# A change to a kernel

A Trainium2 kernel in raw Bass. Each change is traced through the code before it is run; then its result is given, and at the end why.

## The inputs

From the reference program:

~~~python
D_MODEL = 1024
BATCH = 1
SEQ = 2048
DEPTH = 1
D_MIX = D_MODEL
HG_HEADS = 4
HG_DK = 128
HG_DV = 128
HG_WIDTH = HG_HEADS * HG_DV
HG_CHUNK = 64
AT_HEADS = 8
AT_HEAD_DIM = 64
AT_WIDTH = AT_HEADS * AT_HEAD_DIM
DILATED_PATTERNS = ((128, 1), (512, 4), (2048, 16))
ATT_BLOCK = 128
ROPE_THETA = 10000.0
NORM_EPS = 1e-6
IN_SPLITS = (HG_HEADS * HG_DK, HG_HEADS * HG_DK, HG_WIDTH, HG_WIDTH,
             AT_WIDTH, AT_WIDTH, AT_WIDTH, AT_WIDTH)
IN_COLS = sum(IN_SPLITS)
kernel_name = "hgrn2_dilated_attn_parallel_hybrid"
_drawn_inputs = setup_inputs
def setup_inputs(seed: int = 0) -> dict:
    key = jax.random.key(seed)
    ks = jax.random.split(key, 8)
    x = jax.random.normal(ks[0], (BATCH, SEQ, D_MODEL), jnp.float32)
    norm_w = 1.0 + 0.02 * jax.random.normal(ks[1], (DEPTH, D_MODEL), jnp.float32)
    w_in = jax.random.normal(ks[2], (DEPTH, D_MODEL, IN_COLS), jnp.float32) * D_MODEL ** -0.5
    hgrn_lb_logits = 0.5 * jax.random.normal(ks[3], (DEPTH + 1, HG_HEADS * HG_DK), jnp.float32)
    hg_norm_w = 1.0 + 0.02 * jax.random.normal(ks[4], (DEPTH, HG_HEADS * HG_DV), jnp.float32)
    w_out = jax.random.normal(ks[5], (DEPTH, D_MIX, D_MODEL), jnp.float32) * D_MIX ** -0.5
    final_norm_w = 1.0 + 0.02 * jax.random.normal(ks[6], (D_MODEL,), jnp.float32)
    return {"x": x, "norm_w": norm_w, "w_in": w_in, "hgrn_lb_logits": hgrn_lb_logits,
            "hg_norm_w": hg_norm_w, "w_out": w_out, "final_norm_w": final_norm_w}
def setup_inputs(seed=0):
    import zlib
    import numpy as np
    out = dict(_drawn_inputs(seed))
    spreads = {}
    factors = {'norm_w': 4.613, 'hgrn_lb_logits': 2.71, 'hg_norm_w': 7.514, 'final_norm_w': 2.738}
    for name, (base, spread) in spreads.items():
        noise = np.random.default_rng([zlib.crc32(name.encode()), seed]).standard_normal(out[name].shape)
        drawn = base * np.exp(spread * noise) if base else spread * noise
        out[name] = __import__('jax').numpy.asarray(drawn.astype(out[name].dtype))
    for name, factor in factors.items():
        out[name] = (out[name] * factor).astype(out[name].dtype)
    return out
~~~

## The kernel

This version passes the check below. Parts that the changes do not touch are left out, as marked.

~~~python
from contextlib import ExitStack
import numpy as np
import concourse.bass as bass
from concourse import mybir
F32 = mybir.dt.float32
F32R = mybir.dt.float32r
I32 = mybir.dt.int32
ALU = mybir.AluOpType
ACT = mybir.ActivationFunctionType
P = 128
SEQ, D = 2048, 1024
KT_N = D // P
TILES = SEQ // P
HG_UNITS, AT_UNITS = 4, 4
UNITS = HG_UNITS + AT_UNITS
GC = 256
PIECES = 4
OUT_GROUPS = D // GC
X_SLOTS = 4
MX_SLOTS = 4
BLOCKS = 4
BT = SEQ // BLOCKS
CH = BT // P
HD = 64
EPS = 1e-6
PARTS = 3
LEVELS = 5
FILLS = 14
MASKED = -1e30
ONE = 1
HG_STEPS = ([("P", 0), ("K", 0), ("L", 0), ("P", 1)] + [("T", t) for t in range(5)]
            + [("M", 0), ("K", 1), ("L", 1), ("P", 2), ("O", 0), ("T", 5), ("T", 6)]
            + [("M", 1), ("Z", 0), ("K", 2), ("L", 2), ("P", 3), ("O", 1), ("T", 7), ("T", 8)]
            + [("M", 2), ("Z", 1), ("K", 3), ("L", 3), ("T", 9), ("O", 2)] + [("T", t) for t in range(10, 15)]
            + [("M", 3), ("Z", 2), ("T", 15), ("O", 3), ("Z", 3)])
SPLIT_AT = {"prologue": (1, 4, 7, 10), "hgrn": (8, 10, 11, 13), "attention": (1, 4, 7, 10)}
def tiles_before(kind, b):
    return sum(k == "T" for k, _ in HG_STEPS[:HG_STEPS.index((kind, b))])
def blocks_before(kind, tile):
    return sum(k == kind for k, _ in HG_STEPS[:HG_STEPS.index(("T", tile))])
def attention_steps(with_next):
    steps = [("X", 0, 0), ("X", 1, 0), ("Y", 0, 0), ("X", 2, 0), ("Y", 1, 0), ("X", 3, 0), ("Y", 2, 0), ("X", 4, 0),
             ("Y", 3, 0)]
    steps = [(k, i, part) for k, i, _ in steps for part in (range(PARTS) if k == "X" else (0,))]
    nxt = 0
    for i in range(TILES + 2):
        if i + 5 < TILES:
            filler = [("X", i + 5, part) for part in range(PARTS)]
        elif with_next:
            filler = [("T", nxt, part) for part in range(PARTS)]
            nxt += 1
        else:
            filler = []
        if i < TILES:
            steps.append(("G", i, 0))
        steps += filler[0:1]
        closes = i >= 2 and (i - 2) % CH == CH - 1
        if closes:
            steps.append(("E", (i - 2) // CH, 0))
            steps.append(("C", (i - 2) // CH, 0))
            steps += filler[1:2]
        if 1 <= i <= TILES:
            steps.append(("F", i - 1, 0))
        if i < TILES:
            steps.append(("N", i, 0))
        if 1 <= i <= TILES:
            steps.append(("B", i - 1, 0))
        if not closes:
            steps += filler[1:2]
        if i + 4 < TILES:
            steps.append(("Y", i + 4, 0))
        if 1 <= i <= TILES:
            steps.append(("H", i - 1, 0))
        if i < TILES:
            steps.append(("R", i, 0))
        steps += filler[2:3]
        if 1 <= i <= TILES:
            steps.append(("W", i - 1, 0))
            if (i - 1) % CH == CH - 1:
                steps.append(("D", (i - 1) // CH, 0))
    if with_next:
        steps += [("T", t, part) for t in range(nxt, TILES) for part in range(PARTS)]
    return steps
def build(nc, x, w_groups, norm_w, gate_g, lb_logits, final_w, rope, near_mask, far_mask, tri_masks, out):
    vg_dram = nc.dram_tensor("values_gates", (UNITS, SEQ, GC), F32, kind="Internal").ap()
    mixed_dram = nc.dram_tensor("mixed", (SEQ, D), F32, kind="Internal").ap()
    stat_dram = nc.dram_tensor("far_stats", (AT_UNITS, BLOCKS, BT * 4), F32, kind="Internal").ap()
    with ExitStack() as ctx:
        def sb(name, shape, dt=F32):
            return ctx.enter_context(nc.sbuf_tensor(name, shape, dt))
        def sem(name):
            return ctx.enter_context(nc.semaphore(name))
        bank = [ctx.enter_context(nc.psum_tensor(f"bank{i}", [P, 512], F32)) for i in range(8)]
        u_hi = sb("u_hi", [P, KT_N, SEQ], F32R)
        u_lo = sb("u_lo", [P, KT_N, SEQ], F32R)
        w_hi = [sb(f"w_hi{s}", [P, KT_N, GC], F32R) for s in range(2)]
        w_lo = [sb(f"w_lo{s}", [P, KT_N, GC], F32R) for s in range(2)]
        stage = [sb(f"stage{s}", [P, 2, GC]) for s in range(2)]
        ident = sb("ident", [P, P])
        vg_tile = [sb(f"vg_tile{s}", [P, GC]) for s in range(2)]
        sg_tile = [sb(f"sg_tile{s}", [P, P]) for s in range(2)]
        nw = sb("nw", [P, KT_N])
        ROOM = 14000
        room = sb("room", [P, ROOM])
        class Room:
            def __init__(self):
                self.at = 0
            def take(self, *shape):
                n = int(np.prod(shape))
                a = room[:, self.at:self.at + n]
                self.at += n
                assert self.at <= ROOM, self.at
                if len(shape) == 2:
                    a = a.rearrange("p (a b) -> p a b", a=shape[0])
                elif len(shape) == 3:
                    a = a.rearrange("p (a b c) -> p a b c", a=shape[0], b=shape[1])
                return a
        r = Room()
        tri = r.take(3 * P).bitcast(I32).rearrange("p (m t) -> p m t", m=3)
        lb_all, omlb_all = r.take(HG_UNITS), r.take(HG_UNITS)
        lb, omlb = r.take(1), r.take(1)
        lb_in, lb_tmp = r.take(2, HG_UNITS), r.take(HG_UNITS)
        half_neg = r.take(16)
        g_all = r.take(HG_UNITS + 1, P)
        g_cur = r.take(P)
        qb, kb, fb, Ab, Rb, Vb = (r.take(BT) for _ in range(6))
        sgq, osq = r.take(BT), r.take(BT)
# ... lines 128 to 134 left out
        ms_o, rs_o = r.take(CH), r.take(CH)
        p = Room()
        p.at = r.at - 2 * CH * GC - 2 * CH
        xt = [p.take(D) for _ in range(2)]
        p2 = Room()
        p2.at = (3 * P + 2 * HG_UNITS + 2 + 3 * HG_UNITS + 16 + (HG_UNITS + 1) * P + P)
        xn = [p2.take(D) for _ in range(2)]
        xsq = p2.take(D)
        un = [p2.take(KT_N, P) for _ in range(2)]
        xt += [p2.take(D) for _ in range(2)]
        ss, rstd = p2.take(TILES), p2.take(TILES)
        assert p2.at <= r.at - 2 * CH * GC - 2 * CH
        a = Room()
        kT, far_v = a.take(SEQ), a.take(TILES, P)
        near_v = a.take(8, P)
        qT = [a.take(BT) for _ in range(2)]
        p_near, p_far = a.take(2, 2 * P), a.take(2, BT)
        pT = [a.take(4, P) for _ in range(3)]
        oT_near, oT_far = a.take(BT), a.take(BT)
        gate, comb = a.take(CH, P), a.take(CH, P)
        rope_sb = a.take(TILES, 2, HD // 2)
        near_m, far_m = a.take(2 * P), a.take(BT)
        roped = [a.take(4, HD) for _ in range(2)]
        rtmp = a.take(4, HD)
        st_near = [a.take(CH, 4) for _ in range(2)]
        st_far = [a.take(CH, 4) for _ in range(2)]
        st_farn = [a.take(CH, 4) for _ in range(2)]
        top, ea, eb, den, rden, wa, wb, tsum = (a.take(CH, 2) for _ in range(8))
        o = Room()
        mx1, mx2 = o.take(D), o.take(D)
        xr = [o.take(D) for _ in range(3)]
        mx3 = o.take(D)
        xr.append(o.take(D))
        hh = [o.take(D) for _ in range(2)]
        hsq = o.take(D)
        fw = o.take(D)
        mx = [o.take(D), mx1, mx2, mx3]
        ms_f, rs_f, o_half = o.take(TILES), o.take(TILES), o.take(1)
        def strip(half, k):
            return [half[:, k, s * D:(s + 1) * D] for s in range(2)]
        mT_hi = [z.rearrange("p (k t) -> p k t", k=KT_N) for z in strip(u_hi, 4)]
        mT_lo = [z.rearrange("p (k t) -> p k t", k=KT_N) for z in strip(u_lo, 4)]
        wo_hi = w_hi + [u_hi[:, g, :].rearrange("p (k c) -> p k c", k=KT_N) for g in range(2)]
        wo_lo = w_lo + [u_lo[:, g, :].rearrange("p (k c) -> p k c", k=KT_N) for g in range(2)]
        const_ready, tri_landed, lb_landed = sem("const_ready"), sem("tri_landed"), sem("lb_landed")
        lb_step, lb_ready, g_landed = sem("lb_step"), sem("lb_ready"), sem("g_landed")
        x_landed0, x_landed1, xsq_done = sem("x_landed0"), sem("x_landed1"), sem("xsq_done")
        rstd_done, xn_done, xT_done = sem("rstd_done"), sem("xn_done"), sem("xT_done")
        un_done, uhi_done, ulo_done = sem("un_done"), sem("uhi_done"), sem("ulo_done")
        w_landed0, w_landed1, hi_done = sem("w_landed0"), sem("w_landed1"), sem("hi_done")
        lo_done, vz_ready, sig_done = sem("lo_done"), sem("vz_ready"), sem("sig_done")
        gate_done, gated, vg_stored0 = sem("gate_done"), sem("gated"), sem("vg_stored0")
        vg_stored1, q_ready, f_ready = sem("vg_stored1"), sem("q_ready"), sem("f_ready")
# ... lines 188 to 193 left out
        out_stored0, out_stored1, cur_ready = sem("out_stored0"), sem("out_stored1"), sem("cur_ready")
        passed_sp, passed_dve, passed_pool = sem("passed_sp"), sem("passed_dve"), sem("passed_pool")
        rs_half, dve_comb, exp_comb = sem("rs_half"), sem("dve_comb"), sem("exp_comb")
        dve_step, pool_step, qk_ready = sem("dve_step"), sem("pool_step"), sem("qk_ready")
        roped_done, yT_mm, yT_read = sem("roped_done"), sem("yT_mm"), sem("yT_read")
        s_ready, s_taken, e_done = sem("s_ready"), sem("s_taken"), sem("e_done")
# ... lines 200 to 209 left out
        rope_landed = sem("rope_landed")
# ... lines 211 to 220 left out
        def dst_of(group_slot, part):
            return (wo_hi if part == 0 else wo_lo)[group_slot]
        def out_pieces(i, with_next):
            if with_next or not TILES - 7 <= i < TILES - 1:
                return []
            return [(2 * UNITS + 1 + z // PIECES, z % PIECES) for z in range(2 * (i - TILES + 7), 2 * (i - TILES + 8))]
        INTER = 8
        def qk_bank(i):
            return bank[7] if i in (1, 3) else bank[0]
        def vz_bank(t, beside):
            return {"prologue": (bank[7], bank[0]), "hgrn": (bank[7], bank[4]),
                    "attention": (bank[0] if t < INTER else bank[1], bank[0])}[beside][t % 2]
# ... lines 233 to 235 left out
        def _(sp):
            def after(semaphore, value):
                sp.wait_ge(semaphore, value)
                if not isinstance(value, int):
                    sp.sem_inc(passed_sp, 1)
            def load_piece(n, i):
                if not (isinstance(n, int) and 4 * n + i < 2):
                    after(lo_done, n * 4 + (i - 1))
                sp.dma_start(stage[i % 2][:, :, :],
                             w_groups[bass.ds(n, 1), :, 2 * i:2 * i + 2, :].rearrange("a p k c -> (a p) k c"))\
                    .then_inc(w_landed[i % 2], 16)
            def phase1_store(U, t):
                after(gated, U * 16 + (t + 1))
                sp.dma_start(vg_dram[bass.ds(U, 1), t * P:(t + 1) * P, :].rearrange("a t c -> (a t) c"),
                             vg_tile[t % 2][:, :]).then_inc(vg_stored[t % 2], 16)
            for counted in (q_read, f_read, kt_read, st_ready, out_done0, out_done1, lev_ready, kt_mm,
                            u_mm, osq_done, rs_done, fk_ready, o_mm, out_stored0, out_stored1, s_ready,
                            pv_mm, pt_mm, yT_mm, stat_stored, comb_done, comb_stored):
                sp.sem_inc(counted, ONE)
            sp.dma_start(nw[:, :], norm_w).then_inc(const_ready, 16)
            def load_x(t):
                sp.dma_start(xt[t % X_SLOTS], x[t * P:(t + 1) * P, :]).then_inc(x_landed[t % X_SLOTS], 16)
            load_x(0)
            load_piece(0, 0)
            load_x(1)
            load_piece(0, 1)
            sp.dma_start(lb_in, lb_logits).then_inc(lb_landed, 16)
            sp.dma_start(g_all, gate_g).then_inc(g_landed, 16)
            load_x(2)
            load_piece(0, 2)
            load_x(3)
            load_piece(0, 3)
            sp.dma_start(tri, tri_masks).then_inc(tri_landed, 16)
            for step in range(TILES + 5):
                if step >= 5:
                    phase1_store(0, step - 5)
                if step - 3 in SPLIT_AT["prologue"]:
                    load_piece(1, SPLIT_AT["prologue"].index(step - 3))
                if step + X_SLOTS < TILES:
                    after(xn_done, step + 1)
                    load_x(step + X_SLOTS)
            with sp.Fori(0, HG_UNITS) as u:
                def load_vg(b):
                    if b == 0:
                        after(vg_stored[0], u * 128 + 128)
                        after(vg_stored[1], u * 128 + 128)
                    after(out_stored[b % 2], u * 32 + (16 * (b // 2) + ONE))
                    src = vg_dram[bass.ds(u, 1), b * BT:(b + 1) * BT, :]
                    sp.dma_start(vg_blk[b % 2], src.rearrange("a (c t) n -> (a t) c n", c=CH))\
                        .then_inc(vg_loaded[b % 2], 16)
                for kind, i in HG_STEPS:
# ... lines 287 to 294 left out
                    elif kind == "Z":
                        after((out_done0, out_done1)[i % 2], u * 2 + (i // 2 + 1 + ONE))
                        dst = mixed_dram[i * BT:(i + 1) * BT, bass.ds(u * P, P)]
                        sp.dma_start(dst.rearrange("(c t) n -> t c n", c=CH), vg_blk[i % 2][:, :, P:GC])\
                            .then_inc(out_stored[i % 2], 16)
                        if i < 2:
                            load_vg(i + 2)
                    elif kind == "T":
                        if i in SPLIT_AT["hgrn"]:
                            load_piece(2 * u + 3, SPLIT_AT["hgrn"].index(i))
                        phase1_store(u + 1, i)
            after(out_stored[0], HG_UNITS * 32 + ONE)
            after(out_stored[1], HG_UNITS * 32 + ONE)
            sp.dma_start(rope_sb, rope).then_inc(rope_landed, 16)
            sp.dma_start(near_m, near_mask).then_inc(tab_landed, 16)
            sp.dma_start(far_m, far_mask).then_inc(tab_landed, 16)
            def load_mixed(t):
                sp.dma_start(mx[t % MX_SLOTS], mixed_dram[t * P:(t + 1) * P, :]).then_inc(mx_landed[t % MX_SLOTS], 16)
            def load_residual(t):
                sp.dma_start(xr[t % MX_SLOTS], x[t * P:(t + 1) * P, :]).then_inc(xr_landed[t % MX_SLOTS], 16)
            def attention(v, with_next):
                U = v + HG_UNITS
                T0 = v * TILES
                def load_near(g):
                    if g >= 2:
                        after(pv_mm, T0 + (4 * (g - 1) + 1 + ONE))
                    src = vg_dram[bass.ds(U, 1), g * BT:(g + 1) * BT, 0:P]
                    sp.dma_start(near_v[:, (4 * g) % 8:(4 * g) % 8 + 4, :],
                                 src.rearrange("a (c t) n -> (a t) c n", c=CH)).then_inc(nv_landed[g % 2], 16)
                def load_gate(g):
                    after(comb_stored, v * 64 + (16 * g + ONE))
                    src = vg_dram[bass.ds(U, 1), g * BT:(g + 1) * BT, P:GC]
                    sp.dma_start(gate, src.rearrange("a (c t) n -> (a t) c n", c=CH)).then_inc(gate_landed, 16)
                after(vg_stored[0], U * 128 + 128)
                after(vg_stored[1], U * 128 + 128)
                after(pv_mm, T0 + ONE)
                load_near(0)
                for g in range(BLOCKS):
                    src = vg_dram[bass.ds(U, 1), g * BT:(g + 1) * BT, 0:P]
                    sp.dma_start(far_v[:, 4 * g:4 * g + 4, :],
                                 src.rearrange("a (i q) n -> (a i) q n", q=4)).then_inc(fv_landed, 16)
                load_near(1)
                load_gate(0)
                for kind, i, part in attention_steps(with_next):
# ... lines 339 to 360 left out
                    elif kind == "C":
                        after(comb_done, v * 4 + (i + 1 + ONE))
                        dst = mixed_dram[i * BT:(i + 1) * BT, bass.ds(U * P, P)]
                        sp.dma_start(dst.rearrange("(c t) n -> t c n", c=CH), gate).then_inc(comb_stored, 16)
                        if i + 1 < BLOCKS:
                            load_gate(i + 1)
                        elif not with_next:
                            for t in range(MX_SLOTS):
                                load_residual(t)
                            after(comb_stored, T0 * 4 + 64 + ONE)
                            sp.dma_start(fw, final_w).then_inc(tab_landed, 16)
                    elif kind == "F":
                        for n, q in out_pieces(i, with_next):
# ... lines 374 to 381 left out
            for t in range(MX_SLOTS, TILES):
# ... lines 383 to 388 left out
                if t >= MX_SLOTS:
                    z = t - MX_SLOTS
                    after(fin_done, z + 1)
                    sp.dma_start(out[z * P:(z + 1) * P, :], hh[z % 2]).then_inc(fin_stored[z % 2], 16)
            for t in range(TILES - MX_SLOTS, TILES):
                after(fin_done, t + 1)
                sp.dma_start(out[t * P:(t + 1) * P, :], hh[t % 2]).then_inc(fin_stored[t % 2], 16)
            after(fin_stored[0], TILES // 2 * 16)
            after(fin_stored[1], TILES // 2 * 16)
        @block.tensor
        def _(pe):
            def split_matmuls(dst, lhs_hi, lhs_lo, rhs_hi, rhs_lo, tiles=range(KT_N)):
                for k in tiles:
                    nc.tensor.matmul(dst, lhs_hi(k), rhs_hi(k), start=(k == 0), stop=False)
                    nc.tensor.matmul(dst, lhs_hi(k), rhs_lo(k), start=False, stop=False)
                    last = nc.tensor.matmul(dst, lhs_lo(k), rhs_hi(k), start=False, stop=(k == KT_N - 1))
                return last
            part_tiles = [range(0, 3), range(3, 6), range(6, KT_N)]
            def phase1_part(U, t, part):
                if part == 0:
                    if t == 0:
                        pe.wait_ge(lo_done, U * 8 + 4)
                        pe.wait_ge(roped_done, U * 16 - 16 * HG_UNITS)
                    elif t < INTER:
                        pe.wait_ge(sig_done, U * 16 + t)
                    elif t == INTER:
                        pe.wait_ge(s_taken, U * 64 - (64 * HG_UNITS - 4))
                    else:
                        pe.wait_ge(sig_done, U * 16 + (t - 1))
                sl = slice(t * P, (t + 1) * P)
                last = split_matmuls(vz_bank(t, "attention")[:, 0:GC],
# ... lines 420 to 423 left out
            def phase1_tile(U, t, beside):
                if t == 0:
                    pe.wait_ge(lo_done, U * 8 + 4)
                if t >= 2:
                    pe.wait_ge(sig_done, U * 16 + (t - 1))
                if beside == "hgrn" and t % 2:
                    pe.wait_ge(kt_read, U * 4 + (blocks_before("M", t) - BLOCKS + ONE))
                sl = slice(t * P, (t + 1) * P)
                last = split_matmuls(vz_bank(t, beside)[:, 0:GC],
                                     lambda k: u_hi[:, k, sl], lambda k: u_lo[:, k, sl],
                                     lambda k: w_hi[0][:, k, :], lambda k: w_lo[0][:, k, :])
                last.then_inc(vz_ready, 1)
            pe.wait_ge(const_ready, 16 + 1)
            pe.sem_inc(lev_mm, LEVELS)
            def x_transposes(t):
                pe.wait_ge(xn_done, t + 1)
                if t >= 2:
                    pe.wait_ge(un_done, t - 1)
                for k in range(KT_N):
                    last = nc.tensor.transpose(bank[1 + 2 * (t % 2) + k // 4][:, (k % 4) * P:(k % 4 + 1) * P],
                                               xn[t % 2][:, k * P:(k + 1) * P], ident[:, :])
                last.then_inc(xT_done, 1)
# ... lines 446 to 453 left out
            with pe.Fori(0, HG_UNITS) as u:
                for kind, b in HG_STEPS:
                    if kind == "P":
                        if b == 0:
                            pe.wait_ge(lo_done, u * 8 + 8)
                            pe.wait_ge(sig_done, u * 16 + 16)
                        sl = slice(b * BT, (b + 1) * BT)
                        pe.wait_ge(q_read, u * 4 + (b + ONE))
                        split_matmuls(bank[0][:, :], lambda k: w_hi[1][:, k, 0:P], lambda k: w_lo[1][:, k, 0:P],
                                      lambda k: u_hi[:, k, sl], lambda k: u_lo[:, k, sl]).then_inc(q_ready, 1)
                        pe.wait_ge(f_read, u * 4 + (b + ONE))
                        last = split_matmuls(bank[1][:, :], lambda k: w_hi[1][:, k, P:GC], lambda k: w_lo[1][:, k, P:GC],
                                             lambda k: u_hi[:, k, sl], lambda k: u_lo[:, k, sl])
                        last.then_inc(f_ready, 1)
                    elif kind == "M":
                        pe.wait_ge(lev_ready, u * 4 + (b + 1 + ONE))
                        pe.wait_ge(kt_read, u * 4 + (b + ONE))
                        pe.wait_ge(sig_done, u * 16 + (16 + tiles_before("M", b)))
                        for c in range(CH):
                            last = nc.tensor.transpose(bank[4][:, c * P:(c + 1) * P], kb[:, c * P:(c + 1) * P], ident[:, :])
                        last.then_inc(kt_mm, 1)
                        for l, (ka, qa) in enumerate(level_ops):
                            pe.wait_ge(lev_read, u * (4 * LEVELS) + (b * LEVELS + l + 1))
                            for c in range(CH):
                                if 0 < l < LEVELS - 1:
                                    later = qa[:, c * P:(c + 1) * P].rearrange("p (n s h) -> p n s h", s=2, h=4 << l)[:, :, 1, :]
                                    last = nc.tensor.matmul(bank[2 + l % 2][:, c * P // 2:(c + 1) * P // 2],
                                                            ka[:, c * P:(c + 1) * P], later, start=True, stop=True)
                                elif l == 0:
                                    last = nc.tensor.matmul(bank[2 + l % 2][:, c * P:(c + 1) * P], ka[:, c * P:(c + 1) * P],
# ... lines 484 to 508 left out
            def attention(v, with_next):
                U = v + HG_UNITS
                T0 = v * TILES
                for kind, i, part in attention_steps(with_next):
                    g, j = i // CH, i % CH
                    if kind == "X":
                        if i == 0 and part == 0:
                            pe.wait_ge(lo_done, U * 8 + 8)
                            pe.wait_ge(sig_done, U * 16 + 16)
                        elif part == 0 and i != 1:
                            pe.wait_ge(roped_done, T0 + (i if i >= 5 else i - 1))
# ... lines 520 to 535 left out
                    elif kind == "G":
                        pe.wait_ge(yT_read, T0 + min(max(4 * g + 4, i + 4), TILES))
                        q = qT[g % 2]
                        lo = P if i == 0 else 0
# ... lines 540 to 603 left out
            def mixed_transposes(t):
                pe.wait_ge(mx_landed[t % MX_SLOTS], 16 * (t // MX_SLOTS + 1))
                if t >= 2:
                    pe.wait_ge(mlo_done, t - 1)
                for k in range(KT_N):
                    last = nc.tensor.transpose(bank[1 + 2 * (t % 2) + k // 4][:, (k % 4) * P:(k % 4 + 1) * P],
                                               mx[t % MX_SLOTS][:, k * P:(k + 1) * P], ident[:, :])
                last.then_inc(mT_mm, 1)
# ... lines 612 to 625 left out
        def _(act):
            def split_hi(n, i, slot):
                act.wait_ge(w_landed[i % 2], n * 32 + 16 * (i // 2 + 1))
                nc.scalar.copy(dst_of(slot, 0)[:, 2 * i:2 * i + 2, :], stage[i % 2][:, :, :]).then_inc(hi_done, 1)
            def phase1_tile(U, t, beside):
                vz = vz_bank(t, beside)
                act.wait_ge(vz_ready, U * 16 + (t + 1))
                if not (isinstance(U, int) and U == 0 and t < 2):
                    act.wait_ge(vg_stored[t % 2], U * 128 + 16 * (t // 2))
                nc.scalar.copy(vg_tile[t % 2][:, :], vz[:, 0:GC])
                nc.scalar.activation(sg_tile[t % 2][:, :], vz[:, P:GC], ACT.Sigmoid).then_inc(sig_done, 1)
                if t in SPLIT_AT[beside]:
                    if beside == "attention":
                        act.wait_ge(qk_ready, U * 16 - 16 * HG_UNITS)
                    elif beside == "hgrn":
                        act.wait_ge(f_ready, U * 4)
                    split_hi(2 * U + 1, SPLIT_AT[beside].index(t), 1)
            act.wait_ge(lb_landed, 16)
            act.wait_ge(lb_step, 2)
            nc.scalar.activation(lb_in, lb_in, ACT.Exp).then_inc(lb_step, 1)
            for step in range(TILES + 4):
                if step < TILES:
                    act.wait_ge(x_landed[step % X_SLOTS], 16 * (step // X_SLOTS + 1))
                    if step >= 1:
                        act.wait_ge(xsq_done, step)
                    nc.scalar.activation(xsq, xt[step % X_SLOTS], ACT.Square,
                                         accum_out=ss[:, step:step + 1]).then_inc(xsq_done, 1)
                t = step - 2
                if 0 <= t < TILES:
                    act.wait_ge(un_done, t + 1)
                    nc.scalar.copy(u_hi[:, :, t * P:(t + 1) * P], un[t % 2]).then_inc(uhi_done, 1)
                if step < 3:
                    for i in ((0,), (1, 2), (3,))[step]:
                        split_hi(0, i, 0)
                if step >= 4:
                    phase1_tile(0, step - 4, "prologue")
            with act.Fori(0, HG_UNITS) as u:
                for kind, b in HG_STEPS:
                    if kind == "P":
                        if b == 0:
                            act.wait_ge(vz_ready, u * 16 + 16)
                            for i in (0, 1):
                                split_hi(2 * u + 2, i, 0)
                        act.wait_ge(q_ready, u * 4 + (b + 1))
                        act.wait_ge(q_read, u * 4 + (b + ONE))
                        nc.scalar.activation(sgq, bank[0][:, :], ACT.Sigmoid).then_inc(sq_done, 1)
                        if b == 0:
# ... lines 673 to 694 left out
            def attention(v, with_next):
                U = v + HG_UNITS
                T0 = v * TILES
                for kind, i, part in attention_steps(with_next):
# ... lines 699 to 743 left out
                    elif kind == "D":
                        g = i
                        act.wait_ge(dve_comb, v * 4 + (g + 1))
                        nc.scalar.activation(ea, ea, ACT.Exp)
                        nc.scalar.activation(eb, eb, ACT.Exp).then_inc(exp_comb, 1)
                    elif kind == "T" and part == PARTS - 1:
                        phase1_tile(U + 1, i, "attention")
# ... lines 751 to 753 left out
            for t in range(TILES + 2):
# ... lines 755 to 762 left out
                if t >= 2:
# ... lines 764 to 766 left out
                    nc.scalar.activation(hsq, hh[t % 2], ACT.Square, accum_out=ms_f[:, t - 2:t - 1]).then_inc(hsq_done, 1)
        @block.gpsimd
        def _(pool):
            def split_lo(n, i, slot):
                pool.wait_ge(hi_done, n * 4 + (i + 1))
                nc.gpsimd.tensor_tensor(dst_of(slot, 1)[:, 2 * i:2 * i + 2, :], stage[i % 2][:, :, :],
                                        dst_of(slot, 0)[:, 2 * i:2 * i + 2, :].bitcast(F32), ALU.subtract)\
                    .then_inc(lo_done, 1)
            def phase1_tile(U, t, beside):
                pool.wait_ge(sig_done, U * 16 + (t + 1))
                z = vg_tile[t % 2][:, P:GC]
                if beside == "attention":
                    nc.gpsimd.tensor_tensor(z, z, sg_tile[t % 2][:, :], ALU.mult).then_inc(gated, 1)
                else:
                    nc.gpsimd.tensor_tensor(z, z, sg_tile[t % 2][:, :], ALU.mult).then_inc(gate_done, 1)
                    pool.wait_ge(gate_done, U * 16 + (t + 1))
                    nc.gpsimd.tensor_tensor(z, z, g_cur, ALU.mult).then_inc(gated, 1)
                if t in SPLIT_AT[beside]:
                    split_lo(2 * U + 1, SPLIT_AT[beside].index(t), 1)
            nc.gpsimd.memset(ident[:, :], 0.0).then_inc(pool_step, 1)
            nc.gpsimd.memset(half_neg, -0.5).then_inc(pool_step, 1)
            pool.wait_ge(pool_step, 2)
            nc.gpsimd.affine_select(out=ident[:, :], in_=ident[:, :], compare_op=ALU.not_equal, fill=1.0,
                                    base=0, pattern=[[-1, P]], channel_multiplier=1).then_inc(const_ready, 1)
            pool.wait_ge(g_landed, 16)
            nc.gpsimd.tensor_copy(g_cur, g_all[:, 0, :]).then_inc(pool_step, 1)
            own = 3
            for step in range(TILES + 4):
                if step < TILES:
                    pool.wait_ge(xsq_done, step + 1)
                    nc.gpsimd.tensor_scalar(ss[:, step:step + 1], ss[:, step:step + 1], 1.0 / D, EPS,
                                            ALU.mult, ALU.add).then_inc(pool_step, 1)
                    own += 1
                    pool.wait_ge(pool_step, own)
                    nc.gpsimd.tensor_tensor(rstd[:, step:step + 1], ss[:, step:step + 1], half_neg[:, 0:1],
                                            ALU.pow).then_inc(rstd_done, 1)
                if step < 3:
                    for i in ((0,), (1, 2), (3,))[step]:
                        split_lo(0, i, 0)
                if step >= 4:
                    phase1_tile(0, step - 4, "prologue")
            pool.wait_ge(lb_ready, 1)
            with pool.Fori(0, HG_UNITS) as u:
                for kind, b in HG_STEPS:
                    if kind == "P":
                        if b == 0:
                            pool.wait_ge(fk_ready, u * 4 + ONE)
                            pool.wait_ge(gated, u * 16 + 16)
                            nc.gpsimd.tensor_copy(lb, lb_all[:, bass.ds(u, 1)])
                            nc.gpsimd.tensor_copy(omlb, omlb_all[:, bass.ds(u, 1)])
                            nc.gpsimd.tensor_copy(g_cur, g_all[:, bass.ds(u + 1, 1), :].rearrange("p a b -> p (a b)"))\
                                .then_inc(cur_ready, 1)
                            pool.wait_ge(cur_ready, u + 1)
                            for i in range(PIECES):
                                split_lo(2 * u + 2, i, 0)
                    elif kind == "K":
                        pool.wait_ge(f_read, u * 4 + (b + 1 + ONE))
                        pool.sem_inc(passed_pool, 1)
                        nc.gpsimd.tensor_scalar(fb, fb, omlb[:, 0:1], lb[:, 0:1], ALU.mult, ALU.add)
                        nc.gpsimd.tensor_scalar(kb, kb, omlb[:, 0:1], None, ALU.mult).then_inc(fk_ready, 1)
                    elif kind == "O":
                        pool.wait_ge(osq_done, u * 4 + (b + 1 + ONE))
                        if b % 2 == 0:
                            pool.wait_ge(out_done1, u * 2 + (b // 2 + ONE))
                        else:
                            pool.wait_ge(out_done0, u * 2 + (b + 1) // 2 + ONE)
                        pool.sem_inc(passed_pool, 1)
                        nc.gpsimd.tensor_scalar(rs_o, ms_o, 1.0 / P, EPS, ALU.mult, ALU.add).then_inc(rs_half, 1)
                        pool.wait_ge(rs_half, u * 4 + (b + 1))
                        nc.gpsimd.tensor_tensor(rs_o, rs_o, half_neg[:, 0:CH], ALU.pow).then_inc(rs_done, 1)
                    elif kind == "T":
                        phase1_tile(u + 1, b, "hgrn")
            def attention(v, with_next):
                U = v + HG_UNITS
                for kind, i, part in attention_steps(with_next):
                    if kind == "R" and i in (0, 3, 6, 9):
                        split_lo(2 * U + 2, i // 3, 0)
                    elif kind == "W":
                        for n, q in out_pieces(i, with_next):
                            split_lo(n, q, n - 2 * UNITS)
                    elif kind == "T" and part == PARTS - 1:
                        phase1_tile(U + 1, i, "attention")
            with pool.Fori(0, AT_UNITS - 1) as v:
                attention(v, True)
            attention(AT_UNITS - 1, False)
            pool.wait_ge(comb_stored, AT_UNITS * 64 + ONE)
            nc.gpsimd.memset(o_half, -0.5).then_inc(pool_step, 1)
            own += 1
            for t in range(TILES):
                pool.wait_ge(hsq_done, t + 1)
                nc.gpsimd.tensor_scalar(ms_f[:, t:t + 1], ms_f[:, t:t + 1], 1.0 / D, EPS, ALU.mult, ALU.add).then_inc(pool_step, 1)
                own += 1
                pool.wait_ge(pool_step, own)
                nc.gpsimd.tensor_tensor(rs_f[:, t:t + 1], ms_f[:, t:t + 1], o_half, ALU.pow).then_inc(frs_done, 1)
        @block.vector
        def _(dve):
            count = [0]
            def tick(ins):
                count[0] += 1
                ins.then_inc(dve_step, 1)
                return count[0]
            def settle(upto=None):
                dve.wait_ge(dve_step, upto or count[0])
            def restart():
                settle()
                dve.sem_clear(dve_step)
                count[0] = 0
            def tt(dst, a_, b_, op=ALU.mult):
                return nc.vector.tensor_tensor(dst, a_, b_, op)
            dve.wait_ge(lb_landed, 16)
            nc.vector.tensor_tensor(lb_tmp, lb_in[:, 0, :], lb_in[:, 1, :], ALU.max).then_inc(lb_step, 1)
            dve.wait_ge(lb_step, 1)
            nc.vector.tensor_tensor(lb_in, lb_in, lb_tmp[:, None, :].to_broadcast([P, 2, HG_UNITS]),
                                    ALU.subtract).then_inc(lb_step, 1)
            dve.wait_ge(lb_step, 3)
            tick(tt(lb_tmp, lb_in[:, 0, :], lb_in[:, 1, :], ALU.add))
            settle()
            tick(nc.vector.reciprocal(lb_tmp, lb_tmp))
            settle()
            tick(tt(lb_all, lb_in[:, 0, :], lb_tmp))
            settle()
            tick(nc.vector.tensor_scalar(lb_all, lb_all, 1e-6, 1.0 - 1e-6, ALU.max, ALU.min))
            settle()
            nc.vector.tensor_scalar(omlb_all, lb_all, -1.0, 1.0, ALU.mult, ALU.add).then_inc(lb_ready, 1)
            dve.wait_ge(const_ready, 17)
            for step in range(TILES + 2):
                t = step - 1
                if 0 <= t < TILES:
                    dve.wait_ge(xT_done, t + 1)
                    if t >= 2:
                        dve.wait_ge(ulo_done, t - 1)
                    for q in range(2):
                        last = tt(un[t % 2][:, 4 * q:4 * q + 4, :],
                                  bank[1 + 2 * (t % 2) + q][:, :].rearrange("p (k t) -> p k t", k=4),
                                  nw[:, 4 * q:4 * q + 4, None].to_broadcast([P, 4, P]))
                    last.then_inc(un_done, 1)
                if step < TILES:
                    dve.wait_ge(rstd_done, step + 1)
                    if step >= 2:
                        dve.wait_ge(xT_done, step - 1)
                    nc.vector.tensor_scalar(xn[step % 2], xt[step % X_SLOTS], rstd[:, step:step + 1], None,
                                            ALU.mult).then_inc(xn_done, 1)
                t = step - 2
                if t >= 0:
                    dve.wait_ge(uhi_done, t + 1)
                    tt(u_lo[:, :, t * P:(t + 1) * P], un[t % 2], u_hi[:, :, t * P:(t + 1) * P].bitcast(F32),
                       ALU.subtract).then_inc(ulo_done, 1)
            dve.wait_ge(ulo_done, TILES)
            tick(nc.vector.memset(st, 0.0))
            tick(nc.vector.memset(Rb, 1.0))
            dve.wait_ge(tri_landed, 16)
            dve.sem_inc(lev_read, 2)
            def halves(ap, h):
                v_ = ap.rearrange("p (n s h) -> p n s h", s=2, h=h)
                return v_[:, :, 0, :], v_[:, :, 1, :]
            def bc(t_ap, side, h):
                v_ = t_ap.rearrange("p (n s) -> p n s", s=2)[:, :, side]
                return v_[:, :, None].to_broadcast([P, v_.shape[1], h])
            restart()
            with dve.Fori(0, HG_UNITS) as u:
                for kind, b in HG_STEPS:
                    if kind == "P":
# ... lines 929 to 1045 left out
            dve.sem_inc(pt_read, 2)
            dve.wait_ge(rope_landed, 16)
            def attention(v, with_next):
                U = v + HG_UNITS
                T0 = v * TILES
                for kind, i, part in attention_steps(with_next):
# ... lines 1052 to 1128 left out
                    elif kind == "C":
# ... lines 1130 to 1135 left out
                        def v8(ap):
                            return ap.rearrange("p (n d) -> p n d", d=HD)
                        def w8(ap):
                            return ap.rearrange("p c h -> p (c h)")[:, :, None].to_broadcast([P, 2 * CH, HD])
# ... lines 1140 to 1144 left out
                        dve.wait_ge(pt_read, fill + 3)
                        tt(c4, v8(bank[6][:, :]), c4, ALU.add).then_inc(pt_read, 1)
                        dve.wait_ge(gate_landed, v * 64 + 16 * (g + 1))
                        dve.wait_ge(pt_read, fill + 4)
# ... lines 1149 to 1153 left out
            for t in range(TILES + 2):
# ... lines 1155 to 1171 left out
                if t >= 2:
# ... lines 1173 to 1176 left out
                    nc.vector.scalar_tensor_tensor(out=hh[z % 2], in0=hh[z % 2], scalar=rs_f[:, z:z + 1], in1=fw,
                                                   op0=ALU.mult, op1=ALU.mult).then_inc(fin_done, 1)
def constants():
    half = HD // 2
    inv = (np.float32(1.0) / np.power(np.float32(10000.0), np.arange(half, dtype=np.float32) / np.float32(half))).astype(np.float32)
    ang = (np.arange(SEQ, dtype=np.float32)[:, None] * inv[None, :]).astype(np.float32)
    rope = np.stack([np.cos(ang), np.sin(ang)], 1).astype(np.float32).reshape(TILES, P, 2, half)
    rope = np.ascontiguousarray(rope.transpose(1, 0, 2, 3))
# ... lines 1185 to 1187 left out
    step = qi + (CH - 1) * P - np.arange(BT)[None, :]
# ... lines 1189 to 1197 left out
def kernel(x, norm_w, w_in, hgrn_lb_logits, hg_norm_w, w_out, final_norm_w):
    import concourse.bacc as bacc
    from concourse.bass_utils import run_bass_kernel_spmd
    def tiles_of(w):
        return w.reshape(KT_N, P, GC).transpose(1, 0, 2)
# ... lines 1203 to 1213 left out
    rope, near, far, tri = constants()
# ... lines 1215 to 1225 left out
    args = [nc.dram_tensor(k, a.shape, mybir.dt.from_np(a.dtype), kind="ExternalInput").ap() for k, a in arrays.items()]
    out = nc.dram_tensor("out_0", (SEQ, D), F32, kind="ExternalOutput").ap()
# ... lines 1228 to 1231 left out
~~~

## The check

Each version is built for the chip and then run in the instruction-level simulator with its race detector on. The run must end, and the outputs must be finite and agree with the reference within bounds. A version can fail by a data race, a semaphore race, a deadlock, NaN or inf, wrong values, a read of memory that it has not written, or a refusal by the build. The simulator fills memory that was never written with NaN and refuses most reads of bytes that still belong to an earlier tile.

## Change 1, to the kernel above

~~~diff
--- before.py
+++ after.py
@@ -36,6 +36,8 @@
 SPLIT_AT = {"prologue": (1, 4, 7, 10), "hgrn": (8, 10, 11, 13), "attention": (1, 4, 7, 10)}
 def tiles_before(kind, b):
     return sum(k == "T" for k, _ in HG_STEPS[:HG_STEPS.index((kind, b))])
+def odd_before(kind, b):
+    return tiles_before(kind, b) // 2 * 2
 def blocks_before(kind, tile):
     return sum(k == kind for k, _ in HG_STEPS[:HG_STEPS.index(("T", tile))])
 def attention_steps(with_next):
@@ -100,7 +102,7 @@
         vg_tile = [sb(f"vg_tile{s}", [P, GC]) for s in range(2)]
         sg_tile = [sb(f"sg_tile{s}", [P, P]) for s in range(2)]
         nw = sb("nw", [P, KT_N])
-        ROOM = 14000
+        ROOM = 14160
         room = sb("room", [P, ROOM])
         class Room:
             def __init__(self):
@@ -144,6 +146,10 @@
         xt += [p2.take(D) for _ in range(2)]
         ss, rstd = p2.take(TILES), p2.take(TILES)
         assert p2.at <= r.at - 2 * CH * GC - 2 * CH
+        c = Room()
+        c.at = r.at
+        rope_at = r.at
+        rope_sb = c.take(TILES, 2, HD // 2)
         a = Room()
         kT, far_v = a.take(SEQ), a.take(TILES, P)
         near_v = a.take(8, P)
@@ -152,7 +158,6 @@
         pT = [a.take(4, P) for _ in range(3)]
         oT_near, oT_far = a.take(BT), a.take(BT)
         gate, comb = a.take(CH, P), a.take(CH, P)
-        rope_sb = a.take(TILES, 2, HD // 2)
         near_m, far_m = a.take(2 * P), a.take(BT)
         roped = [a.take(4, HD) for _ in range(2)]
         rtmp = a.take(4, HD)
@@ -160,6 +165,7 @@
         st_far = [a.take(CH, 4) for _ in range(2)]
         st_farn = [a.take(CH, 4) for _ in range(2)]
         top, ea, eb, den, rden, wa, wb, tsum = (a.take(CH, 2) for _ in range(8))
+        assert a.at <= rope_at
         o = Room()
         mx1, mx2 = o.take(D), o.take(D)
         xr = [o.take(D) for _ in range(3)]
@@ -168,7 +174,7 @@
         hh = [o.take(D) for _ in range(2)]
         hsq = o.take(D)
         fw = o.take(D)
-        mx = [o.take(D), mx1, mx2, mx3]
+        mx = [room[:, rope_at:rope_at + D], mx1, mx2, mx3]
         ms_f, rs_f, o_half = o.take(TILES), o.take(TILES), o.take(1)
         def strip(half, k):
             return [half[:, k, s * D:(s + 1) * D] for s in range(2)]
@@ -266,6 +272,7 @@
             load_x(3)
             load_piece(0, 3)
             sp.dma_start(tri, tri_masks).then_inc(tri_landed, 16)
+            sp.dma_start(rope_sb, rope).then_inc(rope_landed, 16)
             for step in range(TILES + 5):
                 if step >= 5:
                     phase1_store(0, step - 5)
@@ -305,7 +312,6 @@
                         phase1_store(u + 1, i)
             after(out_stored[0], HG_UNITS * 32 + ONE)
             after(out_stored[1], HG_UNITS * 32 + ONE)
-            sp.dma_start(rope_sb, rope).then_inc(rope_landed, 16)
             sp.dma_start(near_m, near_mask).then_inc(tab_landed, 16)
             sp.dma_start(far_m, far_mask).then_inc(tab_landed, 16)
             def load_mixed(t):
@@ -468,7 +474,7 @@
                     elif kind == "M":
                         pe.wait_ge(lev_ready, u * 4 + (b + 1 + ONE))
                         pe.wait_ge(kt_read, u * 4 + (b + ONE))
-                        pe.wait_ge(sig_done, u * 16 + (16 + tiles_before("M", b)))
+                        pe.wait_ge(sig_done, u * 16 + (16 + odd_before("M", b)))
                         for c in range(CH):
                             last = nc.tensor.transpose(bank[4][:, c * P:(c + 1) * P], kb[:, c * P:(c + 1) * P], ident[:, :])
                         last.then_inc(kt_mm, 1)
@@ -640,9 +646,6 @@
                     elif beside == "hgrn":
                         act.wait_ge(f_ready, U * 4)
                     split_hi(2 * U + 1, SPLIT_AT[beside].index(t), 1)
-            act.wait_ge(lb_landed, 16)
-            act.wait_ge(lb_step, 2)
-            nc.scalar.activation(lb_in, lb_in, ACT.Exp).then_inc(lb_step, 1)
             for step in range(TILES + 4):
                 if step < TILES:
                     act.wait_ge(x_landed[step % X_SLOTS], 16 * (step // X_SLOTS + 1))
@@ -657,6 +660,9 @@
                 if step < 3:
                     for i in ((0,), (1, 2), (3,))[step]:
                         split_hi(0, i, 0)
+                if step == 3:
+                    act.wait_ge(lb_step, 2)
+                    nc.scalar.activation(lb_in, lb_in, ACT.Exp).then_inc(lb_step, 1)
                 if step >= 4:
                     phase1_tile(0, step - 4, "prologue")
             with act.Fori(0, HG_UNITS) as u:
@@ -788,9 +794,7 @@
             pool.wait_ge(pool_step, 2)
             nc.gpsimd.affine_select(out=ident[:, :], in_=ident[:, :], compare_op=ALU.not_equal, fill=1.0,
                                     base=0, pattern=[[-1, P]], channel_multiplier=1).then_inc(const_ready, 1)
-            pool.wait_ge(g_landed, 16)
-            nc.gpsimd.tensor_copy(g_cur, g_all[:, 0, :]).then_inc(pool_step, 1)
-            own = 3
+            own = 2
             for step in range(TILES + 4):
                 if step < TILES:
                     pool.wait_ge(xsq_done, step + 1)
@@ -803,6 +807,10 @@
                 if step < 3:
                     for i in ((0,), (1, 2), (3,))[step]:
                         split_lo(0, i, 0)
+                if step == 3:
+                    pool.wait_ge(g_landed, 16)
+                    nc.gpsimd.tensor_copy(g_cur, g_all[:, 0, :]).then_inc(pool_step, 1)
+                    own += 1
                 if step >= 4:
                     phase1_tile(0, step - 4, "prologue")
             pool.wait_ge(lb_ready, 1)
@@ -873,21 +881,6 @@
                 count[0] = 0
             def tt(dst, a_, b_, op=ALU.mult):
                 return nc.vector.tensor_tensor(dst, a_, b_, op)
-            dve.wait_ge(lb_landed, 16)
-            nc.vector.tensor_tensor(lb_tmp, lb_in[:, 0, :], lb_in[:, 1, :], ALU.max).then_inc(lb_step, 1)
-            dve.wait_ge(lb_step, 1)
-            nc.vector.tensor_tensor(lb_in, lb_in, lb_tmp[:, None, :].to_broadcast([P, 2, HG_UNITS]),
-                                    ALU.subtract).then_inc(lb_step, 1)
-            dve.wait_ge(lb_step, 3)
-            tick(tt(lb_tmp, lb_in[:, 0, :], lb_in[:, 1, :], ALU.add))
-            settle()
-            tick(nc.vector.reciprocal(lb_tmp, lb_tmp))
-            settle()
-            tick(tt(lb_all, lb_in[:, 0, :], lb_tmp))
-            settle()
-            tick(nc.vector.tensor_scalar(lb_all, lb_all, 1e-6, 1.0 - 1e-6, ALU.max, ALU.min))
-            settle()
-            nc.vector.tensor_scalar(omlb_all, lb_all, -1.0, 1.0, ALU.mult, ALU.add).then_inc(lb_ready, 1)
             dve.wait_ge(const_ready, 17)
             for step in range(TILES + 2):
                 t = step - 1
@@ -911,6 +904,23 @@
                     dve.wait_ge(uhi_done, t + 1)
                     tt(u_lo[:, :, t * P:(t + 1) * P], un[t % 2], u_hi[:, :, t * P:(t + 1) * P].bitcast(F32),
                        ALU.subtract).then_inc(ulo_done, 1)
+                if step == 2:
+                    dve.wait_ge(lb_landed, 16)
+                    nc.vector.tensor_tensor(lb_tmp, lb_in[:, 0, :], lb_in[:, 1, :], ALU.max).then_inc(lb_step, 1)
+                    dve.wait_ge(lb_step, 1)
+                    nc.vector.tensor_tensor(lb_in, lb_in, lb_tmp[:, None, :].to_broadcast([P, 2, HG_UNITS]),
+                                            ALU.subtract).then_inc(lb_step, 1)
+                if step == 5:
+                    dve.wait_ge(lb_step, 3)
+                    tick(tt(lb_tmp, lb_in[:, 0, :], lb_in[:, 1, :], ALU.add))
+                    settle()
+                    tick(nc.vector.reciprocal(lb_tmp, lb_tmp))
+                    settle()
+                    tick(tt(lb_all, lb_in[:, 0, :], lb_tmp))
+                    settle()
+                    tick(nc.vector.tensor_scalar(lb_all, lb_all, 1e-6, 1.0 - 1e-6, ALU.max, ALU.min))
+                    settle()
+                    nc.vector.tensor_scalar(omlb_all, lb_all, -1.0, 1.0, ALU.mult, ALU.add).then_inc(lb_ready, 1)
             dve.wait_ge(ulo_done, TILES)
             tick(nc.vector.memset(st, 0.0))
             tick(nc.vector.memset(Rb, 1.0))
~~~

### Trace

1. The diff, in order.
 - `odd_before`: `tiles_before` rounded down to even.
 - `ROOM` goes from 14000 to 14160.
 - `rope_sb` leaves layout `a` and sits at `rope_at = r.at`; `assert a.at <= rope_at` is added. Everything after `comb` in `a` slides down 1024 columns.
 - `mx[0]` becomes `room[:, rope_at:rope_at + D]`; `ms_f, rs_f, o_half` slide down 1024.
 - The `rope` DMA with `rope_landed` moves from behind the two `out_stored` waits to before the prologue loop.
 - PE step "M" waits on `sig_done` with `odd_before`.
 - ACT's Exp on `lb_in` moves to step 3 and drops its `lb_landed` wait.
 - Pool's `g_cur` copy moves to step 3; `own` starts at 2.
 - DVE's `lb` chain moves to steps 2 and 5.

2. Does SBUF still fit? `u_hi` and `u_lo` take 2 x 65536 = 131072 bytes per partition, the four weight buffers 32768, `stage` 4096, `ident` 512, `vg_tile` 2048, `sg_tile` 1024, `nw` 32 and `room` 14160 x 4 = 56640. The sum is 228192, below 224 KiB = 229376. The Trainium skill sets 16 KiB of that aside for descriptor scratch; the earlier total of 227552 already exceeded 212992 and built, so that reserve is not binding here. 1184 bytes of the 224 KiB lie outside these tensors.

3. Layout bounds. `a` without rope: 2048 + 2048 + 1024 + 1024 + 512 + 1024 + 1536 + 1024 + 1024 = 11264 through `comb`. Then `near_m` is 11264..11520, `far_m` 11520..12032, `roped` 12032..12544, `rtmp` 12544..12800, statistics to 12896, `top`..`tsum` to 12960. `c.take` needs `r.at + 1024 <= 14160`, so `r.at` is at most 13136, and the new assert needs at least 12960. Part of `r` is left out, so the exact value is unknown, but the range suffices. If it were outside, the build would stop; 14160 - 1024 = 13136 looks fitted.

4. Is the early rope region free? `xt` from `p` starts at `r.at - 2056` and ends at `r.at - 8`; `p2` is asserted to end earlier. Nothing in `r` passes `r.at`. The rope DMA writes 1024 fresh columns. `mx[0]` is 1024 columns over rope, as it was at 11264..12288 in the old layouts. `ms_f` now begins at 2048 + 3072 + 1024 + 1024 + 2048 + 1024 + 1024 = 11264, on `near_m`, which is also where it lay before (12288 on both sides). These pairs are preserved.

5. `odd_before`. Bank 4 in the hgrn part is used by odd tiles. M0 follows T0..T4: old 5, new 4, and the last odd tile 3 needs 4. M1: 7 to 6, last odd 5. M2: 9 to 8, last odd 7. M3: 15 to 14, last odd 13. ACT signals tiles in order, so each count covers the last odd reader. Even tiles are in bank 7, which "M" transposes do not touch.

6. The moved `lb` chain. DVE at step 2 writes `lb_step` 1 and 2 after waiting `uhi_done` 1, which ACT gives at its step 2. ACT at step 3 first waits `un_done` 2, given by DVE step 2 before the lb lines, then `lb_step` 2. DVE step 5 waits `lb_step` 3; ACT's step 3 gives it without needing DVE beyond step 3. No cycle. `lb_landed` is inherited through `lb_step`. The `tick` counts begin at zero and `settle` follows each link.

7. Pool's `own`: 2, then 3..6 for steps 0..3, the `g_cur` copy makes 7, and step 4 waits for 8 before `phase1_tile(0, 0)` reads `g_cur`. The total after the prologue is 19, equal to the old total. The tail counts agree.

8. Which waits went with the moved rope DMA? Formerly SP executed `after(out_stored[0], HG_UNITS * 32 + ONE)` and `after(out_stored[1], HG_UNITS * 32 + ONE)` and only then issued rope. DVE enters attention through `dve.wait_ge(rope_landed, 16)`. So DVE's attention writes were ordered behind every hgrn store. Now `rope_landed` reaches 16 in the prologue, and the same DVE wait passes at once.

9. Does DVE write anything those stores read? `vg_blk` occupies the 2048 columns before `ms_o, rs_o`, by `p.at = r.at - 2 * CH * GC - 2 * CH`. `vg_blk[1]` therefore starts between 11928 and 12104 and ends between 12952 and 13128. The moved `roped` at 12032..12544 and `rtmp` at 12544..12800 lie in it for every allowed `r.at`. The last "Z" step, block 3 at u = 3, reads `vg_blk[1][:, :, P:GC]`: 128 gate columns in each 256. `roped[0]` spans 256 columns and must meet them. In the old layout `roped` sat at 13056..13568, mostly beyond, and the wait covered any rest.

10. Could another chain order DVE's first `roped` write after that store? It depends on PE's X(0): `pe.wait_ge(lo_done, U * 8 + 8)` and `pe.wait_ge(sig_done, U * 16 + 16)`. For U = 4 these are 40 and 80. `lo_done` comes from weight pieces at hgrn tiles 8, 10, 11 and 13; `sig_done` 80 comes from tile 15, with ACT waiting only on `vg_stored`. All precede the last Z. DVE's own program order gives `out_done1` for block 3, which starts the store and does not await it. `out_stored` is waited on only by SP in the printed lines.

11. SP's later work, `near_m`, `far_m`, `near_v`, does follow the waits. `tab_landed` could carry the order, but masks are needed for scores at G(0), after the Y transposes have already consumed `roped`. DVE's attention body (lines 1052 to 1128) and the end of its hgrn body are left out, so an unseen wait cannot be excluded.

12. Timing: the store moves 256 KB, and the Trainium skill gives roughly 2 µs of fixed DMA cost plus transfer. PE can run X(0) right after its last O matmul, while DVE, ACT and Pool finish block 3. The overlap is practical, and a detector looking for missing order needs no exact overlap.

13. Weighing. The space, `odd_before`, `lb` and `g_cur` moves close. The finding is that `rope_landed` carried the order from the hgrn stores to DVE's attention writes, while the layout slide put `roped` onto `vg_blk[1]`. The forecast is an unordered DVE write against the final store's read of `vg_blk[1]`, reported as a data race before any wrong value in the output is compared. The reservation is the omitted DVE code.

Verdict before the run: it fails with a data race (chance of passing: 17 in 100).

### Result

The version failed with a data race.

~~~text
RaceCondition: Single-core race (core 0)
WRITE(room) without proper synchronization with prior op READ(room) that updates out_stored0 to 129, but this WRITE only waited on out_stored0 >= 113. The prior op is SDMA packets on HWDGE queue of SP (qSPDynamicHW) engines 0,1,2,3,4,5,6,7,8,9,10,11,12,13,14,15 (#170 on engine 0).
Prior Instruction I-435 :  SP DMACopy out=[dt.float32@mixed_set:R[SP_tmp_433][[1024, 128], [131072, 4], [1, 128]], R64[SP_bcreg1_lo:SP_bcreg1_hi]] in=[dt.float32@room_set+11170:[[14160, 128], [256, 4], [1, 128]], R64[SP_bcreg1_lo:SP_bcreg1_hi]] queue=qSPDynamicHW mode=Copy oob_is_err=True cce_op=AluOpType.bypass single_packet=False ant_dge_precooked=True  update:S[out_stored0]+=16
Current Instruction I-10310 : DVE TensorTensor wait:S[dve_step]>=0 out=[dt.float32@room_set+12032:[[14160, 128], [64, 4], [1, 32]]] in=[dt.float32@bank0_set:[[512, 128], [64, 4], [1, 32]], dt.float32@room_set+13098:[[14160, 128], [0, 4], [1, 32]]] op=AluOpType.mult  update:S[dve_step]++1
~~~

## Trying a fix

Steps 8 and 9 found it. `I-10310` writes `roped[0]` from 12032; `I-435`, block 2's store at `u` 3 (129), reads `vg_blk[0]` gates 11170 to 12066. DVE knows only 113. Block 3's store meets `roped[0]` too, so the fix makes DVE wait for both final counts before its first attention write.

~~~diff
--- before.py
+++ after.py
@@ -1056,4 +1056,6 @@
             dve.sem_inc(pt_read, 2)
             dve.wait_ge(rope_landed, 16)
+            dve.wait_ge(out_stored0, HG_UNITS * 32 + ONE)
+            dve.wait_ge(out_stored1, HG_UNITS * 32 + ONE)
             def attention(v, with_next):
                 U = v + HG_UNITS
~~~

Each semaphore ends at 1 + 4 x 2 x 16 = 129, the value SP already awaits, so every hgrn store has finished reading before DVE writes `roped`. SP issues these stores without needing DVE's attention part, so no cycle arises. The early rope load stays and space is unchanged. The risk left is an attention write of another engine, in left-out lines, that does not follow DVE. Chance of passing: 88 in 100.

The patched version passed the check.

The pass confirms that the two waits together close the gap and that no left-out write of ACT or Pool races. The message names only `out_stored0`; that the wait on `out_stored1` is needed is read from the layout, since neither wait was run alone. The patched version was not run on a chip. It cures the fault by giving DVE the order that SP's waits once gave. The early rope load stays, but DVE's first rotation can no longer overlap the last hgrn stores. The forecast's remaining risk rested on left-out lines.

## Why change 1 failed

The deciding rule is the Trainium skill's: engines synchronise only through semaphores, and the end of a DMA is known from its full increment, not from a partial count. Before the change, SP issued rope behind both `out_stored` waits, so `rope_landed` carried that order to DVE. A chip could store rotated values into `mixed` (not run).

The trace in hindsight. Steps 8 to 10 decided it: the moved rope DMA lost the `out_stored` waits, and no chain put the slid `roped` behind the stores.

Step 9 is false in "lie in it for every allowed `r.at`": with its own start bound of 12104, 12032 can lie below. In this build `vg_blk[1]` spans 12066..13090, so `roped[0]` begins 34 columns earlier, in `vg_blk[0]`. The reported store is therefore block 2's, where the trace named block 3's.

Step 10's "ACT waiting only on `vg_stored`" is false: tile 15 also waits on `vz_ready`.

The range of `r.at` and the DVE body rested on left-out lines. The first run settles both for this pair: `r.at` is 13098, and no unseen wait closed the gap.

To carry over. When a load is issued earlier, list the waits that stood before its old place and see which engine took order from its semaphore. When a layout slides in the same change, recompute which earlier buffers that engine's first writes now cover, neighbours of the expected one included.
